# Full-depth score matmuls with zero-padded query halves for differential heads, and the SBUF re-layout that makes room for them

A Trainium2 kernel in raw Bass, reviewed for correctness before it was run.

## The reference

~~~python
import math
import jax, jax.numpy as jnp
from jax import lax
import numpy as np
D_MODEL = 2048
BATCH = 1
SEQ = 256
DEPTH = 1
MEM_LEN = 256
HEAD_DIM = 128
DIFF_HEADS = 8
DIFF_HALF = HEAD_DIM // 2
DIFF_WIDTH = DIFF_HEADS * HEAD_DIM
MOBA_HEADS = 8
MOBA_WIDTH = MOBA_HEADS * HEAD_DIM
D_MIX = DIFF_WIDTH + MOBA_WIDTH
IN_COLS = 3 * DIFF_WIDTH + 3 * MOBA_WIDTH + D_MIX
MOBA_BLOCK = 256
MOBA_TOPK = 3
MOBA_Q_CHUNK = 32
DENSE_Q_BLOCK = 128
MEM_HEADS = 4
MEM_WIDTH = MEM_HEADS * HEAD_DIM
EPS = 1e-6
SPLITS = [DIFF_WIDTH, 2 * DIFF_WIDTH, 3 * DIFF_WIDTH,
          3 * DIFF_WIDTH + MOBA_WIDTH, 3 * DIFF_WIDTH + 2 * MOBA_WIDTH,
          3 * DIFF_WIDTH + 3 * MOBA_WIDTH]
kernel_name = "hybrid_diffattn_moba_gated_memxattn"
def rmsnorm(x, g):
    xf = x.astype(jnp.float32)
    r = lax.rsqrt(jnp.mean(xf * xf, axis=-1, keepdims=True) + EPS)
    return (xf * r).astype(x.dtype) * g
def alibi_slopes(n):
    return jnp.asarray(2.0 ** (-8.0 * np.arange(1, n + 1) / n), dtype=jnp.float32)
def diff_attention(q, k, v, lam, subln_g, lam_init, slopes):
    B, H, S = q.shape[:3]
    nqb = S // DENSE_Q_BLOCK
    scale = DIFF_HALF ** -0.5
    kpos = jnp.arange(S)
    qb = q.reshape(B, H, nqb, DENSE_Q_BLOCK, 2, DIFF_HALF).transpose(2, 0, 1, 3, 4, 5)
    def one_block(args):
        i, qi = args
        qpos = i * DENSE_Q_BLOCK + jnp.arange(DENSE_Q_BLOCK)
        dist = (qpos[:, None] - kpos[None, :]).astype(jnp.float32)
        bias = -slopes[:, None, None] * dist
        logits = jnp.einsum('bhqcd,bhkcd->bhcqk', qi, k).astype(jnp.float32) * scale
        logits = jnp.where(dist >= 0, logits + bias[None, :, None], -jnp.inf)
        p = jax.nn.softmax(logits, axis=-1)
        attn = p[:, :, 0] - lam.astype(jnp.float32) * p[:, :, 1]
        return jnp.einsum('bhqk,bhkd->bhqd', attn.astype(v.dtype), v)
    o = lax.map(one_block, (jnp.arange(nqb), qb))
    o = o.transpose(1, 2, 0, 3, 4).reshape(B, H, S, HEAD_DIM)
    return rmsnorm(o, subln_g) * (1.0 - lam_init)
def moba_attention(q, k, v, slopes):
    B, H, S, D = q.shape
    nb = -(-S // MOBA_BLOCK)
    pad = nb * MOBA_BLOCK - S
    scale = D ** -0.5
    tk = min(MOBA_TOPK, nb)
    kpad = jnp.pad(k, ((0, 0), (0, 0), (0, pad), (0, 0)))
    vpad = jnp.pad(v, ((0, 0), (0, 0), (0, pad), (0, 0)))
    kb = kpad.reshape(B, H, nb, MOBA_BLOCK, D)
    vb = vpad.reshape(B, H, nb, MOBA_BLOCK, D)
    kmean = jnp.mean(kb.astype(jnp.float32), axis=3)
    nqc = S // MOBA_Q_CHUNK
    qc = q.reshape(B, H, nqc, MOBA_Q_CHUNK, D).transpose(2, 0, 1, 3, 4)
    bi = jnp.arange(B)[:, None, None, None]
    hi = jnp.arange(H)[None, :, None, None]
    blk = jnp.arange(MOBA_BLOCK)
    def one_chunk(args):
        i, qi = args
        start = i * MOBA_Q_CHUNK
        cur = start // MOBA_BLOCK
        qpos = start + jnp.arange(MOBA_Q_CHUNK)
        gate = jnp.einsum('bhqd,bhnd->bhqn', qi.astype(jnp.float32), kmean)
        gate = jnp.where(jnp.arange(nb) < cur, gate, -jnp.inf)
        _, idx = lax.top_k(gate, tk)
        valid = idx < cur
        kg = kb[bi, hi, idx]
        vg = vb[bi, hi, idx]
        lg = jnp.einsum('bhqd,bhqjsd->bhqjs', qi, kg).astype(jnp.float32) * scale
        spos = idx[..., None] * MOBA_BLOCK + blk
        gdist = (qpos[None, None, :, None, None] - spos).astype(jnp.float32)
        lg = lg - slopes[None, :, None, None, None] * gdist
        lg = jnp.where(valid[..., None], lg, -jnp.inf).reshape(B, H, MOBA_Q_CHUNK, tk * MOBA_BLOCK)
        own_k = lax.dynamic_slice_in_dim(kpad, cur * MOBA_BLOCK, MOBA_BLOCK, axis=2)
        own_v = lax.dynamic_slice_in_dim(vpad, cur * MOBA_BLOCK, MOBA_BLOCK, axis=2)
        lo = jnp.einsum('bhqd,bhsd->bhqs', qi, own_k).astype(jnp.float32) * scale
        odist = (qpos[:, None] - (cur * MOBA_BLOCK + blk)[None, :]).astype(jnp.float32)
        lo = jnp.where(odist >= 0, lo - slopes[:, None, None] * odist, -jnp.inf)
        p = jax.nn.softmax(jnp.concatenate([lg, lo], axis=-1), axis=-1)
        pg = p[..., :tk * MOBA_BLOCK].reshape(B, H, MOBA_Q_CHUNK, tk, MOBA_BLOCK).astype(v.dtype)
        po = p[..., tk * MOBA_BLOCK:].astype(v.dtype)
        return (jnp.einsum('bhqjs,bhqjsd->bhqd', pg, vg)
                + jnp.einsum('bhqs,bhsd->bhqd', po, own_v))
    o = lax.map(one_chunk, (jnp.arange(nqc), qc))
    return o.transpose(1, 2, 0, 3, 4).reshape(B, H, S, D)
def setup_inputs(seed: int = 0) -> dict:
    key = jax.random.key(seed)
    ks = jax.random.split(key, 16)
    f32 = jnp.float32
    def w(k, shape, fan_in):
        return jax.random.normal(k, shape, f32) * fan_in ** -0.5
    def gain(k, shape):
        return 1.0 + 0.02 * jax.random.normal(k, shape, f32)
    return {
        "x": jax.random.normal(ks[0], (BATCH, SEQ, D_MODEL), f32),
        "mem": jax.random.normal(ks[1], (BATCH, MEM_LEN, D_MODEL), f32),
        "norm_mix_g": gain(ks[2], (DEPTH, D_MODEL)),
        "w_in": w(ks[3], (DEPTH, D_MODEL, IN_COLS), D_MODEL),
        "lambda_q1": 0.1 * jax.random.normal(ks[4], (DEPTH, DIFF_HALF), f32),
        "lambda_k1": 0.1 * jax.random.normal(ks[5], (DEPTH, DIFF_HALF), f32),
        "lambda_q2": 0.1 * jax.random.normal(ks[6], (DEPTH, DIFF_HALF), f32),
        "lambda_k2": 0.1 * jax.random.normal(ks[7], (DEPTH, DIFF_HALF), f32),
        "subln_g": gain(ks[8], (DEPTH, HEAD_DIM)),
        "w_out": w(ks[9], (DEPTH, D_MIX, D_MODEL), D_MIX),
        "norm_mem_g": gain(ks[10], (DEPTH, D_MODEL)),
        "mem_norm_g": gain(ks[11], (DEPTH, D_MODEL)),
        "w_q_mem": w(ks[12], (DEPTH, D_MODEL, MEM_WIDTH), D_MODEL),
        "w_kv_mem": w(ks[13], (DEPTH, D_MODEL, 2 * MEM_WIDTH), D_MODEL),
        "w_o_mem": w(ks[14], (DEPTH, MEM_WIDTH, D_MODEL), MEM_WIDTH),
        "final_g": gain(ks[15], (D_MODEL,)),
    }
def reference(x, mem, norm_mix_g, w_in, lambda_q1, lambda_k1, lambda_q2, lambda_k2,
              subln_g, w_out, norm_mem_g, mem_norm_g, w_q_mem, w_kv_mem, w_o_mem, final_g):
    B, S, _ = x.shape
    M = mem.shape[1]
    diff_slopes = alibi_slopes(DIFF_HEADS)
    moba_slopes = alibi_slopes(MOBA_HEADS)
    for l in range(DEPTH):
        h = rmsnorm(x, norm_mix_g[l])
        proj = jnp.einsum('bsd,de->bse', h, w_in[l])
        dq, dk, dv, mq, mk, mv, gate = jnp.split(proj, SPLITS, axis=-1)
        dq = dq.reshape(B, S, DIFF_HEADS, 2, DIFF_HALF).transpose(0, 2, 1, 3, 4)
        dk = dk.reshape(B, S, DIFF_HEADS, 2, DIFF_HALF).transpose(0, 2, 1, 3, 4)
        dv = dv.reshape(B, S, DIFF_HEADS, HEAD_DIM).transpose(0, 2, 1, 3)
        lam_init = 0.8 - 0.6 * math.exp(-0.3 * l)
        lam = (jnp.exp(jnp.sum(lambda_q1[l].astype(jnp.float32) * lambda_k1[l].astype(jnp.float32)))
               - jnp.exp(jnp.sum(lambda_q2[l].astype(jnp.float32) * lambda_k2[l].astype(jnp.float32)))
               + lam_init)
        d_out = diff_attention(dq, dk, dv, lam, subln_g[l], lam_init, diff_slopes)
        d_out = d_out.transpose(0, 2, 1, 3).reshape(B, S, DIFF_WIDTH)
        mq = mq.reshape(B, S, MOBA_HEADS, HEAD_DIM).transpose(0, 2, 1, 3)
        mk = mk.reshape(B, S, MOBA_HEADS, HEAD_DIM).transpose(0, 2, 1, 3)
        mv = mv.reshape(B, S, MOBA_HEADS, HEAD_DIM).transpose(0, 2, 1, 3)
        m_out = moba_attention(mq, mk, mv, moba_slopes)
        m_out = m_out.transpose(0, 2, 1, 3).reshape(B, S, MOBA_WIDTH)
        y = jnp.concatenate([d_out, m_out], axis=-1) * jax.nn.silu(gate)
        x = x + jnp.einsum('bse,ed->bsd', y, w_out[l])
        h2 = rmsnorm(x, norm_mem_g[l])
        mn = rmsnorm(mem, mem_norm_g[l])
        q = jnp.einsum('bsd,de->bse', h2, w_q_mem[l]).reshape(B, S, MEM_HEADS, HEAD_DIM)
        kv = jnp.einsum('bmd,de->bme', mn, w_kv_mem[l])
        km, vm = jnp.split(kv, 2, axis=-1)
        km = km.reshape(B, M, MEM_HEADS, HEAD_DIM)
        vm = vm.reshape(B, M, MEM_HEADS, HEAD_DIM)
        logits = jnp.einsum('bshd,bmhd->bhsm', q, km).astype(jnp.float32) * HEAD_DIM ** -0.5
        p = jax.nn.softmax(logits, axis=-1).astype(vm.dtype)
        o = jnp.einsum('bhsm,bmhd->bshd', p, vm).reshape(B, S, MEM_WIDTH)
        x = x + jnp.einsum('bse,ed->bsd', o, w_o_mem[l])
    return rmsnorm(x, final_g)
_drawn_inputs = setup_inputs
def setup_inputs(seed=0):
    import zlib
    import numpy as np
    out = dict(_drawn_inputs(seed))
    spreads = {}
    factors = {'norm_mix_g': 4.109,
     'lambda_k1': 5.593,
     'lambda_q2': 5.852,
     'subln_g': 8.0,
     'norm_mem_g': 8.0,
     'mem_norm_g': 8.0,
     'final_g': 2.744}
    for name, (base, spread) in spreads.items():
        noise = np.random.default_rng([zlib.crc32(name.encode()), seed]).standard_normal(out[name].shape)
        drawn = base * np.exp(spread * noise) if base else spread * noise
        out[name] = __import__('jax').numpy.asarray(drawn.astype(out[name].dtype))
    for name, factor in factors.items():
        out[name] = (out[name] * factor).astype(out[name].dtype)
    return out
~~~

## The kernel before

This version passed the check below.

Parts that the change does not touch are left out, as marked.

~~~python
from contextlib import ExitStack
import concourse.bass as bass
from concourse import mybir
F32 = mybir.dt.float32
F32R = mybir.dt.float32r
I32 = mybir.dt.int32
U16 = mybir.dt.uint16
ACT = mybir.ActivationFunctionType
ALU = mybir.AluOpType
AX = mybir.AxisListType
P = 128
SEQ = 256
DM = 2048
NT = SEQ // P
KO = DM // P
COLS = 512
GK = 4
NG = KO // GK
HEADS = 8
PAIRS = 2 * HEADS // 2
KIND_PAIRS = HEADS // 2
HALF_D = P // 2
PAIR_HALVES = 4 * NG
SPLITS = 4
RAW = 8
EPS = 1e-6
LAM_INIT = 0.2
MASKED = -3.0e38
DIFF_SCALE = float(HALF_D) ** -0.5
HEAD_SCALE = float(P) ** -0.5
RSQRT_SEED = float(0x5F3759DF)
RSQRT_STEPS = 10
class Kind:
    def __init__(self, name, maps, scale, first_pair):
        self.name, self.maps, self.scale, self.first_pair = name, maps, scale, first_pair
        self.diff = maps == 2
DIFF = Kind("diff", 2, DIFF_SCALE, 0)
MOBA = Kind("moba", 1, HEAD_SCALE, KIND_PAIRS)
TAIL = ([("out", 0, g) for g in range(3)] + [("out", 1, g) for g in range(3)]
# ... lines 40 to 45 left out
STREAM = [(what, n, g, hf) for what, n, g in TAIL for hf in range(2)] + [
    ("wo", n, 0, hf) for n in range(4) for hf in range(2)]
TURNS = (("mem", 0), ("mem", 1), ("mem", 2), ("mem", 3), ("x1", 0), ("x1", 1), ("x1", 2), ("x1", 3))
TURN_SPLIT = ((12, 13), (14, 15), (16, 17), (20, 21), (23, 24), (27, 28), (33, 34), (39, 39))
TURN_MERGE = (15, 18, 20, 26, 27, 31, 36, 42)
TURN_OUT = (19, 22, 25, 29, 30, 32, 40, 43)
KM_TURN = (44, 45)
PM_TURN_AT = 60
WO_PIECES = (((0, 512, 2), (512, 512, 3), (1024, 512, 4), (1536, 512, 5)),
             ((0, 512, 0), (512, 512, 1), (1024, 512, 6), (1536, 256, 7), (1792, 256, 2)))
X_PARTS = ((0, 256), (256, 512), (512, 1024), (1024, 1536), (1536, 2048))
X_PART_BEFORE = (0, 1, 2, None, 3, None, 4, None)
X_PART_OF = (0, 0, 1, 1, 2, 2, 2, 2, 3, 3, 3, 3, 4, 4, 4, 4)
SINGLE = 5
ROWS_BEHIND = {0: (2,), 1: (3,), 2: (4, 5), 4: (6, 7), 6: (8, 9, 10, 11), 10: (12, 13, 14, 15)}
LAST_PIECE = (1, len(WO_PIECES[1]) - 1)
OUT_DVE = (slice(0, 256), slice(256, 768))
OUT_ACT = (slice(768, 1280), slice(1280, WO_PIECES[1][-1][0]))
OUT_LAST = slice(WO_PIECES[1][-1][0], DM)
WARM_UP = (3, 2)
QK_TURN_AT = 1
Y_TURN_AT = 6
P_TURN_AT = (10, 11)
MEM_LOAD_AT = 14
# ... lines 70 to 73 left out
WINDOW = Slots(6, 10, None, 15)
LAST = Slots(5, 8, 8, 11)
def done_at(what, n, g):
    return TAIL_HALF0 + 2 * (TAIL.index((what, n, g)) + 1)
def wait(engine, semaphore, value):
    if isinstance(value, int) and value <= 0:
        return
    engine.wait_ge(semaphore, value)
def program(nc, x, mem, norm_mix_g, w_in, lambda_q1, lambda_k1, lambda_q2, lambda_k2,
            subln_g, w_out, norm_mem_g, mem_norm_g, w_q_mem, w_kv_mem, w_o_mem, final_g, out):
    with ExitStack() as ctx:
        def sbuf(name, shape, dtype=F32):
            return ctx.enter_context(nc.sbuf_tensor(name, shape, dtype))
        def sem(name):
            return ctx.enter_context(nc.semaphore(name))
        w_raw = sbuf("w_raw", [P, RAW, GK // 2, COLS])
        w_hi = sbuf("w_hi", [P, SPLITS, GK // 2, COLS], F32R)
        w_lo = sbuf("w_lo", [P, SPLITS, GK // 2, COLS], F32R)
        aT = sbuf("aT", [P, KO, 2, SEQ], F32R)
        aT_hi, aT_lo = aT[:, :, 0, :], aT[:, :, 1, :]
        yT_hi = sbuf("yT_hi", [P, KO, SEQ], F32R)
        yT_lo = sbuf("yT_lo", [P, KO, SEQ], F32R)
        cT_hi = sbuf("cT_hi", [P, GK, SEQ], F32R)
        cT_lo = sbuf("cT_lo", [P, GK, SEQ], F32R)
        xs = sbuf("xs", [P, NT, DM])
        mems = sbuf("mems", [P, NT, DM])
        qT_hi = sbuf("qT_hi", [P, 2, SEQ], F32R)
        qT_lo = sbuf("qT_lo", [P, 2, SEQ], F32R)
        kT_parts = sbuf("kT_parts", [P, 2, 2, SEQ], F32R)
        v_sb = sbuf("v_sb", [P, NT, 2 * P])
        probT = sbuf("probT", [P, 2, 3, P])
        r_row = sbuf("r_row", [P, SEQ])
        ones_row = sbuf("ones_row", [1, P])
        alibi = sbuf("alibi", [P, 2, SEQ])
        pool = sbuf("pool", [P, 9 * COLS])
        ident = sbuf("ident", [P, P])
        dist = sbuf("dist", [P, SEQ])
        slopes = sbuf("slopes", [P, 2 * HEADS])
        mix_gain = sbuf("mix_gain", [KO, P])
        gains = sbuf("gains", [2 * KO + 1, P])
        gainsT = sbuf("gainsT", [P, 3 * KO + 1])
        small = sbuf("small", [P, 160])
        wo_hi = yT_hi[:, :, :].rearrange("p k s -> p (k s)").rearrange("p (h k n) -> p h k n", k=GK // 2, n=COLS)
        wo_lo = yT_lo[:, :, :].rearrange("p k s -> p (k s)").rearrange("p (h k n) -> p h k n", k=GK // 2, n=COLS)
        final_gs = w_raw[:, 0:2].rearrange("p h k n -> p (h k n)")
        def carve(tensor, start, *shape):
            size = 1
            for s in shape:
                size *= s
            flat = tensor[:, start:start + size]
            if len(shape) == 1:
                return flat, start + size
            names = "abcd"[:len(shape)]
            view = flat.rearrange(f"p ({' '.join(names)}) -> p {' '.join(names)}",
                                  **{n: s for n, s in zip(names, shape)})
            return view, start + size
        qkT_sb, at = carve(pool, 0, 4, SEQ)
        gate_sb, at = carve(pool, at, NT, 2 * P)
        sig_sb, at = carve(pool, at, NT, 2 * P)
        prob_sb, at = carve(pool, at, 2, 2, SEQ + P)
        y_sb, at = carve(pool, at, NT, 2 * P)
        junk, at = carve(pool, at, COLS)
        assert at <= 9 * COLS
        r_rows = y_sb[:, :, 0:P]
        junk_row, _ = carve(pool, 0, DM)
        lam_in, _ = carve(pool, DM, 4, HALF_D)
        lam_prod, _ = carve(pool, DM + 4 * HALF_D, 2, HALF_D)
        qm_sb, at = carve(pool, 0, NT, COLS)
        km_sb, at = carve(pool, at, NT, COLS)
        vm_sb = qm_sb
        qmT_sb, at = carve(pool, at, 4, SEQ)
        kmT_sb, at = carve(pool, at, 4, SEQ)
        assert at <= 8 * COLS
        mem_flat = mems[:, :, :].rearrange("p t d -> p (t d)")
        km_planes, _ = carve(pool, 0, NT, COLS)
        km_planesT, _ = carve(pool, 4 * COLS, NT, COLS)
        pm_sb, at = carve(mem_flat, 0, NT, 4, SEQ)
        pmT_sb, at = carve(mem_flat, at, NT, 4, 2, P)
        pm_planes, _ = carve(pool, 0, NT, 2, COLS)
        pm_planesT, _ = carve(pool, 4 * COLS, NT, 2, COLS)
        result = mems
        prob_planes, at = carve(mem_flat, 0, 2, SEQ + P)
        prob_planes = prob_planes.bitcast(U16)
        probT_planes, at = carve(mem_flat, at, 2, SEQ + P)
        probT_planes = probT_planes.bitcast(U16)
        qk_planes, at = carve(mem_flat, at, NT, COLS)
        qk_planes = qk_planes.bitcast(U16)
        qkT_planes, at = carve(mem_flat, at, NT, COLS)
        qkT_planes = qkT_planes.bitcast(U16)
        y_planes, at = carve(mem_flat, at, NT, 2 * P)
        y_planes = y_planes.bitcast(U16)
        assert at <= NT * DM
        block_planes, block_planesT = [], []
        for b in range(2):
# ... lines 168 to 221 left out
        ps = ctx.enter_context(nc.psum_tensor("ps", [P, 8, COLS], F32))
# ... lines 223 to 263 left out
        r_row_ready = sem("r_row_ready")
        qk_planes_ready = sem("qk_planes_ready")
        qk_turned = [sem("qk_turned0"), sem("qk_turned1")]
        qk_merged = sem("qk_merged")
        k_scaled = sem("k_scaled")
        y_planes_ready = sem("y_planes_ready")
        y_turned = sem("y_turned")
        y_merged = sem("y_merged")
        alibi_ready = sem("alibi_ready")
        gate_ready = sem("gate_ready")
        v_ready = sem("v_ready")
        silu_steps = sem("silu_steps")
        qkT_hi_ready = sem("qkT_hi_ready")
        qkT_ready = sem("qkT_ready")
        scores_made = sem("scores_made")
        logits_ready = sem("logits_ready")
        max_ready = sem("max_ready")
        exp_ready = sem("exp_ready")
        mix_steps = sem("mix_steps")
        attn_ready = sem("attn_ready")
        planes_ready = sem("planes_ready")
        planes_turned = [sem("planes_turned0"), sem("planes_turned1")]
        probT_ready = sem("probT_ready")
        pv_made = sem("pv_made")
        o_summed = sem("o_summed")
        y_steps = {"diff": sem("y_steps_diff"), "moba": sem("y_steps_moba")}
        y_ready = sem("y_ready")
        yT_made = sem("yT_made")
# ... lines 292 to 328 left out
        in_slabs = w_in[0].rearrange("(h k p) (s c) -> h p k s c", k=GK // 2, p=P, c=HEADS * P)
        tail_groups = {"out": w_out[0].rearrange(rows, k=GK // 2, p=P),
                       "qm": w_q_mem[0].rearrange(rows, k=GK // 2, p=P),
                       "km": w_kv_mem[0].rearrange(rows, k=GK // 2, p=P),
                       "vm": w_kv_mem[0].rearrange(rows, k=GK // 2, p=P),
                       "wo": w_o_mem[0].rearrange(rows, k=GK // 2, p=P)}
        x_tiles = x[0].rearrange("(t p) d -> p t d", p=P)
        mem_tiles = mem[0].rearrange("(t p) d -> p t d", p=P)
        out_tiles = out[0].rearrange("(t p) d -> p t d", p=P)
        kT_rows = kT_parts[:, :, :, :].rearrange("p u r s -> p (u r) s")
        def qm_rows(g, hf):
            if g == 1:
                return kT_rows[:, 2 * hf:2 * hf + 2], (qT_hi, qT_lo)[hf], 0
            if g == 0:
                return cT_hi, cT_lo, 2 * hf
            return yT_hi, yT_lo, (g - 2) * GK + 2 * hf
        def merged_rows(b):
            source, n = TURNS[b]
            return mems[:, :, n * COLS:(n + 1) * COLS] if source == "mem" else block_planes[b % 2]
        def turn_operands(b, k):
            source, n = TURNS[b]
            rows_k = merged_rows(b)[:, :, k * P:(k + 1) * P]
            if source == "x1":
                his, los, at_k = qm_rows(n, k // 2)
                hi, lo = his[:, at_k + k % 2], los[:, at_k + k % 2]
            else:
                hi, lo = aT_hi[:, GK * n + k], aT_lo[:, GK * n + k]
            gain = {"x1": KO, "mem": 2 * KO}[source] + GK * n + k
            by_tile = "p (t q) -> p t q"
            return rows_k, hi.rearrange(by_tile, q=P), lo.rearrange(by_tile, q=P), gainsT[:, gain:gain + 1]
        def omT_banks(t):
            return ps[:, 4:8, 0:P] if t == 0 else ps[:, 1, :].rearrange("p (h q) -> p h q", q=P)
        block = ctx.enter_context(nc.Block())
        @block.sync
        def _(sp):
            SLABS = {("diff", 0): (0, 1), ("diff", 1): (2, 6), ("moba", 0): (3, 4), ("moba", 1): (5, 7)}
            def load_pair_half(kind, pair, local, n):
                wait(sp, lo_made, PAIR_HALVES * pair + n - RAW + 1)
                for part, slab in enumerate(SLABS[kind.name, n // (2 * NG)]):
                    sp.dma_start(w_raw[:, n % RAW, :, part * 2 * P:(part + 1) * 2 * P],
                                 in_slabs[n % (2 * NG)][:, :, slab, bass.ds(2 * P * local, 2 * P)]
                                 ).then_inc(half_loaded[n % RAW], 16)
# ... lines 371 to 373 left out
            def turn_probabilities(a, u):
                sp.wait_ge(planes_ready, 2 * a + u + 1)
                sp.nop(nofuse=True)
                sp.dma_start_transpose(probT_planes[:, u].rearrange("p (i q) -> p i q", q=P), prob_planes[:, u]
                                       ).then_inc(planes_turned[u], 16)
# ... lines 379 to 383 left out
            def turn_y(a):
                sp.wait_ge(y_planes_ready, a + 1)
                sp.nop(nofuse=True)
                sp.dma_start_transpose(yT_planes.rearrange("p t c -> p (t c)").rearrange("p (i q) -> p i q", q=P),
                                       y_planes.rearrange("p t c -> p (t c)")).then_inc(y_turned, 16)
            def turns(n, j, y_too=True):
                if n == QK_TURN_AT:
                    for t in range(NT):
# ... lines 392 to 461 left out
                sp.dma_start(out_tiles[:, 1, cols], result[:, 1, cols]).then_inc(out_stored, 16)
            sp.wait_ge(out_stored, 16 * 6)
        CONSTS = 2 + 2 * HEADS
        @block.gpsimd
        def _(pool_e):
            pool_e.memset(ident[:, :], 0.0).then_inc(ident_ready, 1)
            pool_e.memset(warm, 0.0).then_inc(warm_ready, 1)
            pool_e.iota(dist[:, :], pattern=[[1, SEQ]], base=-P, channel_multiplier=-1,
                        allow_small_or_imprecise_dtypes=True).then_inc(consts_ready, 1)
            pool_e.wait_ge(ident_ready, 1)
            pool_e.affine_select(out=ident[:, :], in_=ident[:, :], compare_op=ALU.not_equal, fill=1.0,
                                 base=0, pattern=[[-1, P]], channel_multiplier=1).then_inc(ident_ready, 1)
            pool_e.wait_ge(consts_ready, 1)
            pool_e.affine_select(out=dist[:, :], in_=dist[:, :], compare_op=ALU.is_ge, fill=MASKED,
                                 base=P, pattern=[[-1, SEQ]], channel_multiplier=1).then_inc(consts_ready, 1)
            for h in range(HEADS):
                for kind in range(2):
                    pool_e.memset(slopes[:, kind * HEADS + h:kind * HEADS + h + 1],
                                  2.0 ** (-8.0 * (h + 1) / HEADS)).then_inc(consts_ready, 1)
            pool_e.memset(ones_row[:, :], 1.0).then_inc(ones_ready, 1)
        @block.tensor
        def _(pe):
            def last_values_half(half, slot, hi, lo, k0):
                pe.wait_ge(lo_made, half + 1)
                for t in range(NT):
                    tok = slice(t * P, (t + 1) * P)
                    acc = ps[:, 2 + t, :]
                    for k in range(GK // 2):
                        pe.matmul(acc, hi[:, k0 + k, tok], w_hi[:, slot, k], start=False, stop=False)
                        pe.matmul(acc, hi[:, k0 + k, tok], w_lo[:, slot, k], start=False, stop=False)
                        m = pe.matmul(acc, lo[:, k0 + k, tok], w_hi[:, slot, k], start=False, stop=k == GK // 2 - 1)
                    m.then_inc((vm_first_done, half_done)[t], 1)
            def half_group(half, slot, banks, hi, lo, k0, first, last):
                wait(pe, lo_made, half + 1)
                for k in range(GK // 2):
                    for t in range(NT):
                        tok = slice(t * P, (t + 1) * P)
                        acc = ps[:, banks[t], :]
                        pe.matmul(acc, hi[:, k0 + k, tok], w_hi[:, slot, k], start=first and k == 0, stop=False)
                        pe.matmul(acc, hi[:, k0 + k, tok], w_lo[:, slot, k], start=False, stop=False)
                        m = pe.matmul(acc, lo[:, k0 + k, tok], w_hi[:, slot, k], start=False,
                                      stop=last and k == GK // 2 - 1)
# ... lines 504 to 517 left out
            def first_half_group(n):
                slot = n % SPLITS
                for i in range(GK // 2):
                    k = 2 * n + i
                    first, last = k == 0, k == KO - 1
                    pe.wait_ge(rows_hi, k + 1)
                    pe.wait_ge(k_hi if i == 0 and n < SINGLE else hi_made, n + 1)
                    for t in range(NT):
                        pe.matmul(ps[:, t, :], aT_hi[:, k, t * P:(t + 1) * P], w_hi[:, slot, i],
                                  start=first, stop=False)
                    pe.wait_ge(rows_lo, k + 1)
                    for t in range(NT):
                        pe.matmul(ps[:, t, :], aT_lo[:, k, t * P:(t + 1) * P], w_hi[:, slot, i],
                                  start=False, stop=False)
                    pe.wait_ge(k_lo if i == 0 and n < SINGLE else lo_made, n + 1)
                    for t in range(NT):
                        m = pe.matmul(ps[:, t, :], aT_hi[:, k, t * P:(t + 1) * P], w_lo[:, slot, i],
                                      start=False, stop=last)
                    if i == 1:
                        m.then_inc(half_done, 1)
                    for later in ROWS_BEHIND.get(k, ()):
                        transpose_rows(later)
                    if k == 1:
                        transpose_gains()
            def attend_scores(n, a, kind):
                if n == 13:
                    pe.wait_ge(qkT_ready, 2 * a + 2)
                    wait(pe, y_ready, a)
                    for u in range(2):
                        parts = [slice(c * HALF_D, (c + 1) * HALF_D) if kind.diff else slice(0, P)
                                 for c in range(kind.maps)]
                        for lhs, rhs, first, last in ((qT_hi, 0, True, False), (qT_hi, 1, False, False),
                                                      (qT_lo, 0, False, True)):
                            for c, part in enumerate(parts):
                                pe.matmul(ps[:, 4 + 2 * u + c, 0:SEQ], lhs[part, u, P:SEQ], kT_parts[part, u, rhs],
                                          start=first, stop=last)
                        for c, part in enumerate(parts):
                            pe.matmul(ps[:, 4 + 2 * u + c, SEQ:2 * SEQ], qT_hi[part, u, 0:P],
                                      kT_parts[part, u, :, 0:P], start=True, stop=False)
                        for c, part in enumerate(parts):
                            m = pe.matmul(ps[:, 4 + 2 * u + c, SEQ + P:2 * SEQ], qT_lo[part, u, 0:P],
                                          kT_parts[part, u, 0, 0:P], start=False, stop=True)
                        m.then_inc(scores_made, 1)
            def attend_values(n, a, slots):
                if n == slots.values:
                    pe.wait_ge(v_ready, 2 * a + 2)
                    for u in range(2):
                        pe.wait_ge(probT_ready, 2 * a + u + 1)
                        head = slice(u * P, (u + 1) * P)
                        for t, i, kt in ((0, 2, 0), (1, 0, 0), (1, 1, 1)):
                            m = pe.matmul(ps[:, 4 + u, t * P:(t + 1) * P], probT[:, u, i], v_sb[:, kt, head],
                                          start=kt == 0, stop=kt == t)
                        m.then_inc(pv_made, 1)
                if n == slots.yT_made:
# ... lines 572 to 576 left out
                    m.then_inc(yT_made, 1)
            def pair_window(j, kind, first=False):
                for n in range(PAIR_HALVES):
                    within = n % (2 * NG)
# ... lines 581 to 606 left out
            pe.wait_ge(mix_gain_loaded, 16)
            pe.transpose(ps[:, 3, 0:KO], mix_gain[:, :], ident[0:KO, 0:KO]).then_inc(gainsT_made, 1)
            transpose_rows(0)
            transpose_rows(1)
# ... lines 611 to 719 left out
        def _(act):
            def split_hi(half, i, turn, tail=False):
                act.wait_ge(half_loaded[i % RAW], 32 * (turn + i // RAW + 1))
                raw = w_raw[:, i % RAW]
                if tail and i in range(WO_HALF0, WO_HALF0 + SPLITS):
                    act.activation(wo_hi[:, i - WO_HALF0], raw, ACT.Copy).then_inc(hi_made, 1)
                    return
                behind = 2 * SPLITS if tail and i >= WO_HALF0 else SPLITS
                wait(act, half_done, half - behind + 1)
                act.activation(w_hi[:, i % SPLITS], raw, ACT.Copy).then_inc(hi_made, 1)
            def rows_out_hi(k):
                act.wait_ge(rows_made, k + 1)
                act.activation(aT_hi[:, k], ps[:, 4 + k % 4, 0:SEQ], ACT.Identity, scale=gainsT[:, k:k + 1]
                               ).then_inc(rows_hi, 1)
            def first_split_hi(n):
                for i in range(GK // 2):
# ... lines 736 to 739 left out
                    else:
                        act.wait_ge(half_loaded[n], 32)
                    act.activation(w_hi[:, n % SPLITS, i], w_raw[:, n, i], ACT.Copy).then_inc((k_hi, hi_made)[i], 1)
            def split_turn(b, t):
                source, n = TURNS[b]
# ... lines 745 to 793 left out
            def merge_y(a):
                act.wait_ge(y_turned, 16 * a + 16)
                act.nop(nofuse=True)
                for t in range(NT):
                    act.activation(yT_sb[:, :, t * P:(t + 1) * P].bitcast(U16)
                                   .rearrange("p u (q h) -> p h u q", h=2),
                                   yT_planes[:, t].rearrange("p (h u q) -> p h u q", h=2, q=P), ACT.Copy
                                   ).then_inc(y_merged, 1)
            def alibi_pair(a):
# ... lines 803 to 808 left out
            def attend_scores(n, a, kind):
                if n == 8:
                    act.wait_ge(half_done, PAIR_HALVES * a + PAIR_HALVES // 2)
                    for t in range(NT):
                        act.activation(qk_planes[:, t].rearrange("p (h c) -> p h c", h=2),
                                       ps[:, t, :].bitcast(U16).rearrange("p (c h) -> p h c", h=2), ACT.Copy
                                       ).then_inc(qk_planes_ready, 1)
                if n == 9:
                    alibi_pair(a)
                if n in (10, 11):
                    merge_qk(a, n - 10)
                if n == 12:
                    act.wait_ge(qk_merged, 2 * a + 2)
                    act.activation(qT_hi[:, :, :], qkT_sb[:, 0:2], ACT.Copy).then_inc(qkT_hi_ready, 1)
                    act.wait_ge(k_scaled, a + 1)
                    act.activation(kT_parts[:, :, 0, :], qkT_sb[:, 2:4], ACT.Copy).then_inc(qkT_hi_ready, 1)
                if n == 15:
                    exponentials(a, 0, kind)
            def exponentials(a, u, kind):
                act.wait_ge(max_ready, 2 * a + u + 1)
                for c in range(kind.maps):
                    for t in (1, 0):
                        cols = slice(0, SEQ) if t == 1 else slice(SEQ, SEQ + P)
                        m = act.activation(prob_sb[:, u, c, cols], prob_sb[:, u, c, cols], ACT.Exp,
                                           bias=neg_max[:, u, t, c:c + 1], accum_out=exp_sum[:, c, u, t:t + 1])
                m.then_inc(exp_ready, 1)
            def attend_values(n, a, kind, slots):
                if n == 0:
                    exponentials(a, 1, kind)
                if n in (1, 2):
                    u = n - 1
                    if kind.diff:
                        act.wait_ge(attn_ready, 2 * (a - kind.first_pair) + u + 1)
                    else:
                        act.wait_ge(exp_ready, 2 * a + u + 1)
                    act.activation(prob_planes[:, u].rearrange("p (h c) -> p h c", h=2),
                                   prob_sb[:, u, 0, :].bitcast(U16).rearrange("p (c h) -> p h c", h=2), ACT.Copy
                                   ).then_inc(planes_ready, 1)
                if n in (2, 3):
# ... lines 848 to 876 left out
            def pair_window(j, before, kind):
                for n in range(PAIR_HALVES):
                    split_hi(PAIR_HALVES * j + n + 2, n + 2, 2 * j)
                    attend_values(n, j - 1, before, WINDOW)
                    attend_scores(n, j, kind)
            act.dma_start(mix_gain[:, :], norm_mix_g[0].rearrange("(k p) -> k p", p=P)).then_inc(mix_gain_loaded, 16)
            act.wait_ge(warm_ready, 1)
            act.activation(warm, warm, ACT.Exp).then_inc(warm_ready, 1)
            for row, vec in ((0, norm_mem_g), (KO, mem_norm_g)):
                act.dma_start(gains[row:row + KO, :], vec[0].rearrange("(k p) -> k p", p=P)).then_inc(gains_loaded, 16)
            act.dma_start(gains[2 * KO:2 * KO + 1, :], subln_g).then_inc(gains_loaded, 16)
            act.wait_ge(gainsT_ready, 1)
            def sum_squares(t, part):
                loaded = range(3) if part == 0 else range(3, len(X_PARTS))
                for n in loaded:
                    act.wait_ge(x_loaded[n], 16)
                cols = slice(part * DM // 2, (part + 1) * DM // 2)
                act.activation(junk_row[:, 0:DM // 2], xs[:, t, cols], ACT.Square,
                               accum_out=x_sq2[:, t, part:part + 1]).then_inc(x_summed, 1)
                act.wait_ge(x_summed, 2 * part + t + 1)
            for n in range(SINGLE):
                first_split_hi(n)
            split_hi(5, 5, 0)
            rows_out_hi(10)
            split_hi(6, 6, 0)
            rows_out_hi(11)
            split_hi(7, 7, 0)
            rows_out_hi(12)
            sum_squares(0, 0)
            rows_out_hi(13)
            split_hi(8, 8, 0)
            rows_out_hi(14)
            sum_squares(1, 0)
            rows_out_hi(15)
            split_hi(9, 9, 0)
            for n in range(2 * NG, PAIR_HALVES):
                split_hi(n + 2, n + 2, 0)
                if n == 8:
                    sum_squares(0, 1)
                    sum_squares(1, 1)
                if n == 9:
                    act.wait_ge(lam_dots, 2)
                    act.activation(lam_exp[0:1, :], lam_dot[0:1, :], ACT.Exp).then_inc(lam_exps, 1)
                attend_scores(n, 0, DIFF)
            act.wait_ge(r_x_ready, 1)
            with act.Fori(1, KIND_PAIRS) as j:
                pair_window(j, DIFF, DIFF)
            pair_window(KIND_PAIRS, DIFF, MOBA)
            with act.Fori(KIND_PAIRS + 1, PAIRS) as j:
                pair_window(j, MOBA, MOBA)
            for i in range(2 * len(TAIL)):
                split_hi(TAIL_HALF0 + i + 2, i + 2, 2 * PAIRS, True)
                if i <= LAST.yT:
                    attend_values(i, PAIRS - 1, MOBA, LAST)
# ... lines 931 to 980 left out
            for t in range(NT):
                act.wait_ge(omT_made, t + 1)
                act.activation(cT_hi[:, :, t * P:(t + 1) * P],
                               omT_banks(t), ACT.Copy).then_inc(omT_hi_ready, 1)
                for i in ((1, 2), (3,))[t]:
                    split_hi(TAIL_HALF0 + WO_HALF0 + SPLITS + i, WO_HALF0 + SPLITS + i, 2 * PAIRS, True)
# ... lines 987 to 1009 left out
        def _(dve):
            def split_lo(half, i, tail=False):
                over_yT = tail and i in range(WO_HALF0, WO_HALF0 + SPLITS)
                hi = wo_hi[:, i - WO_HALF0] if over_yT else w_hi[:, i % SPLITS]
                lo = wo_lo[:, i - WO_HALF0] if over_yT else w_lo[:, i % SPLITS]
                dve.wait_ge(hi_made, half + 1)
                dve.tensor_tensor(lo, w_raw[:, i % RAW], hi.bitcast(F32), ALU.subtract).then_inc(lo_made, 1)
            def rows_out_lo(k):
                dve.wait_ge(rows_hi, k + 1)
                dve.scalar_tensor_tensor(aT_lo[:, k], ps[:, 4 + k % 4, 0:SEQ], gainsT[:, k:k + 1],
                                         aT_hi[:, k].bitcast(F32), ALU.mult, ALU.subtract).then_inc(rows_lo, 1)
            def first_split_lo(n):
                for i in range(GK // 2):
                    rows_out_lo(2 * n + i)
                    dve.wait_ge((k_hi, hi_made)[i], n + 1)
                    dve.tensor_tensor(w_lo[:, n % SPLITS, i], w_raw[:, n, i], w_hi[:, n % SPLITS, i].bitcast(F32),
                                      ALU.subtract).then_inc((k_lo, lo_made)[i], 1)
            def merge_turn(b):
                for t in range(NT):
# ... lines 1029 to 1052 left out
            def silu_piece(a, i):
                t, half = i // 2, slice((i % 2) * P, (i % 2 + 1) * P)
                dve.wait_ge(gate_ready, 2 * a + t + 1)
                s, gate = sig_sb[:, t, half], gate_sb[:, t, half]
                dve.tensor_scalar(s, s, 1.0, None, ALU.add).then_inc(silu_steps, 1)
                dve.wait_ge(silu_steps, 12 * a + 3 * i + 1)
                dve.reciprocal(s, s).then_inc(silu_steps, 1)
                dve.wait_ge(silu_steps, 12 * a + 3 * i + 2)
                dve.tensor_tensor(gate, gate, s, ALU.mult).then_inc(silu_steps, 1)
            def attend_scores(n, a, kind):
                local = a - kind.first_pair
                if n == 12:
                    dve.wait_ge(qk_merged, 2 * a + 2)
                    dve.tensor_tensor(qkT_sb[:, 2:4], qkT_sb[:, 2:4],
                                      r_row[:, :].unsqueeze(1).to_broadcast([P, 2, SEQ]), ALU.mult
                                      ).then_inc(k_scaled, 1)
                    for i, (hi, lo) in enumerate(((qT_hi[:, :, :], qT_lo[:, :, :]),
                                                  (kT_parts[:, :, 0, :], kT_parts[:, :, 1, :]))):
                        dve.wait_ge(qkT_hi_ready, 2 * a + i + 1)
                        dve.tensor_tensor(lo, qkT_sb[:, 2 * i:2 * i + 2], hi.bitcast(F32), ALU.subtract
                                          ).then_inc(qkT_ready, 1)
                if n in (14, 15):
                    u = n - 14
                    r = r_q[kind.name]
                    dve.wait_ge(scores_made, 2 * a + u + 1)
                    dve.wait_ge(alibi_ready, 2 * a + u + 1)
                    banks = ps[:, 4 + 2 * u:4 + 2 * u + kind.maps, :]
                    tile0 = prob_sb[:, u, 0:kind.maps, SEQ:SEQ + P]
                    for t, cols, d in ((0, slice(SEQ, SEQ + P), slice(P, SEQ)), (1, slice(0, SEQ), slice(0, SEQ))):
                        bias = alibi[:, u, d].unsqueeze(1).to_broadcast([P, kind.maps, cols.stop - cols.start])
                        dve.scalar_tensor_tensor(prob_sb[:, u, 0:kind.maps, cols], banks[:, :, cols], r[:, t:t + 1],
                                                 bias, ALU.mult, ALU.add).then_inc(logits_ready, 1)
                    dve.wait_ge(logits_ready, 6 * a + 3 * u + 1)
                    dve.scalar_tensor_tensor(tile0, banks[:, :, SEQ + P:2 * SEQ], r[:, 0:1], tile0,
                                             ALU.mult, ALU.add).then_inc(logits_ready, 1)
                    for i, (t, cols) in enumerate(((1, slice(0, SEQ)), (0, slice(SEQ, SEQ + P)))):
                        dve.wait_ge(logits_ready, 6 * a + 3 * u + i + 2)
                        m = dve.tensor_reduce(neg_max[:, u, t, 0:kind.maps], prob_sb[:, u, 0:kind.maps, cols],
                                              axis=AX.X, op=ALU.max, negate=True)
                    m.then_inc(max_ready, 1)
            def attend_values(n, a, kind, slots):
                local = a - kind.first_pair
                if n in (0, 1) and kind.diff:
                    u = n
                    dve.wait_ge(exp_ready, 2 * a + u + 1)
# ... lines 1098 to 1176 left out
            dve.wait_ge(gainsT_made, 1)
            dve.tensor_copy(gainsT[:, 0:KO], ps[:, 3, 0:KO]).then_inc(gainsT_ready, 1)
            dve.wait_ge(gainsT_ready, 1)
            for n in range(SINGLE):
# ... lines 1181 to 1189 left out
            dve.wait_ge(gainsT_made, 2)
            dve.tensor_copy(gainsT[:, KO:3 * KO + 1], ps[:, 2, 0:2 * KO + 1]).then_inc(gainsT_ready, 1)
            dve.wait_ge(gainsT_ready, 2)
            dve.tensor_scalar(sub_gain, gainsT[:, 3 * KO:3 * KO + 1], 1.0 - LAM_INIT, None, ALU.mult
# ... lines 1194 to 1197 left out
            for n in range(2 * NG, PAIR_HALVES):
# ... lines 1199 to 1224 left out
                if n == 11:
                    dve.wait_ge(r_row_made, 1)
                    dve.wait_ge(lam_made, 1)
                    dve.tensor_copy(r_row[:, :], ps[:, 6, 0:SEQ]).then_inc(r_row_ready, 1)
                    dve.tensor_copy(neg_lam, ps[:, 6, SEQ:SEQ + 1]).then_inc(r_row_ready, 1)
                    dve.wait_ge(r_row_ready, 2)
# ... lines 1231 to 1296 left out
            for t in range(NT):
                dve.wait_ge(omT_hi_ready, t + 1)
                tok = slice(t * P, (t + 1) * P)
                dve.tensor_tensor(cT_lo[:, :, tok], omT_banks(t),
                                  cT_hi[:, :, tok].bitcast(F32), ALU.subtract).then_inc(omT_ready, 1)
                if t == 0:
                    i = WO_HALF0 + SPLITS + 1
# ... lines 1304 to 1355 left out
_INS = ["x", "mem", "norm_mix_g", "w_in", "lambda_q1", "lambda_k1", "lambda_q2", "lambda_k2",
        "subln_g", "w_out", "norm_mem_g", "mem_norm_g", "w_q_mem", "w_kv_mem", "w_o_mem", "final_g"]
def kernel(**inputs):
# ... lines 1359 to 1363 left out
    for name in _INS:
        a = np.ascontiguousarray(inputs[name])
        arrays[f"in_{name}"] = a
        args.append(nc.dram_tensor(f"in_{name}", a.shape, mybir.dt.from_np(a.dtype), kind="ExternalInput").ap())
    out = nc.dram_tensor("out", (1, SEQ, DM), F32, kind="ExternalOutput").ap()
# ... lines 1369 to 1372 left out
~~~

## The change

Each differential head has two score maps, previously computed as 64-row matmuls over the two partition halves of `qT` and `kT_parts`. The query tensors now carry a map axis: map `c` holds its own 64 rows and zeros elsewhere, so every score matmul contracts over all 128 partitions. GpSimd clears both query tensors once at the start, and ACT and DVE then refresh only the live rows for each pair. To pay for the larger tensors, `pool` shrinks by 512 columns, `junk` becomes a view of `probT`, and `mix_gain` becomes a view of `r_row`.

~~~diff
--- before.py
+++ after.py
@@ -96,21 +96,20 @@
         cT_hi = sbuf("cT_hi", [P, GK, SEQ], F32R)
         cT_lo = sbuf("cT_lo", [P, GK, SEQ], F32R)
         xs = sbuf("xs", [P, NT, DM])
         mems = sbuf("mems", [P, NT, DM])
-        qT_hi = sbuf("qT_hi", [P, 2, SEQ], F32R)
-        qT_lo = sbuf("qT_lo", [P, 2, SEQ], F32R)
+        qT_hi = sbuf("qT_hi", [P, 2, 2, SEQ], F32R)
+        qT_lo = sbuf("qT_lo", [P, 2, 2, SEQ], F32R)
         kT_parts = sbuf("kT_parts", [P, 2, 2, SEQ], F32R)
         v_sb = sbuf("v_sb", [P, NT, 2 * P])
         probT = sbuf("probT", [P, 2, 3, P])
         r_row = sbuf("r_row", [P, SEQ])
         ones_row = sbuf("ones_row", [1, P])
         alibi = sbuf("alibi", [P, 2, SEQ])
-        pool = sbuf("pool", [P, 9 * COLS])
+        pool = sbuf("pool", [P, 8 * COLS])
         ident = sbuf("ident", [P, P])
         dist = sbuf("dist", [P, SEQ])
         slopes = sbuf("slopes", [P, 2 * HEADS])
-        mix_gain = sbuf("mix_gain", [KO, P])
         gains = sbuf("gains", [2 * KO + 1, P])
         gainsT = sbuf("gainsT", [P, 3 * KO + 1])
         small = sbuf("small", [P, 160])
         wo_hi = yT_hi[:, :, :].rearrange("p k s -> p (k s)").rearrange("p (h k n) -> p h k n", k=GK // 2, n=COLS)
@@ -131,11 +130,12 @@
         gate_sb, at = carve(pool, at, NT, 2 * P)
         sig_sb, at = carve(pool, at, NT, 2 * P)
         prob_sb, at = carve(pool, at, 2, 2, SEQ + P)
         y_sb, at = carve(pool, at, NT, 2 * P)
-        junk, at = carve(pool, at, COLS)
-        assert at <= 9 * COLS
+        assert at <= 8 * COLS
+        junk = probT[:, :, :, :].rearrange("p u i q -> p (u i q)")[:, 0:COLS]
         r_rows = y_sb[:, :, 0:P]
+        mix_gain = r_row[0:KO, P:2 * P]
         junk_row, _ = carve(pool, 0, DM)
         lam_in, _ = carve(pool, DM, 4, HALF_D)
         lam_prod, _ = carve(pool, DM + 4 * HALF_D, 2, HALF_D)
         qm_sb, at = carve(pool, 0, NT, COLS)
@@ -272,8 +272,9 @@
         alibi_ready = sem("alibi_ready")
         gate_ready = sem("gate_ready")
         v_ready = sem("v_ready")
         silu_steps = sem("silu_steps")
+        q_zeroed = sem("q_zeroed")
         qkT_hi_ready = sem("qkT_hi_ready")
         qkT_ready = sem("qkT_ready")
         scores_made = sem("scores_made")
         logits_ready = sem("logits_ready")
@@ -337,15 +338,17 @@
         out_tiles = out[0].rearrange("(t p) d -> p t d", p=P)
         kT_rows = kT_parts[:, :, :, :].rearrange("p u r s -> p (u r) s")
         def qm_rows(g, hf):
             if g == 1:
-                return kT_rows[:, 2 * hf:2 * hf + 2], (qT_hi, qT_lo)[hf], 0
+                return kT_rows[:, 2 * hf:2 * hf + 2], (qT_hi[:, 0], qT_lo[:, 0])[hf], 0
             if g == 0:
                 return cT_hi, cT_lo, 2 * hf
             return yT_hi, yT_lo, (g - 2) * GK + 2 * hf
         def merged_rows(b):
             source, n = TURNS[b]
             return mems[:, :, n * COLS:(n + 1) * COLS] if source == "mem" else block_planes[b % 2]
+        def q_parts(kind):
+            return [slice(c * HALF_D, (c + 1) * HALF_D) for c in range(2)] if kind.diff else [slice(0, P)]
         def turn_operands(b, k):
             source, n = TURNS[b]
             rows_k = merged_rows(b)[:, :, k * P:(k + 1) * P]
             if source == "x1":
@@ -470,8 +473,10 @@
                         allow_small_or_imprecise_dtypes=True).then_inc(consts_ready, 1)
             pool_e.wait_ge(ident_ready, 1)
             pool_e.affine_select(out=ident[:, :], in_=ident[:, :], compare_op=ALU.not_equal, fill=1.0,
                                  base=0, pattern=[[-1, P]], channel_multiplier=1).then_inc(ident_ready, 1)
+            for q in (qT_hi, qT_lo):
+                pool_e.memset(q[:, :, :, :].bitcast(F32), 0.0).then_inc(q_zeroed, 1)
             pool_e.wait_ge(consts_ready, 1)
             pool_e.affine_select(out=dist[:, :], in_=dist[:, :], compare_op=ALU.is_ge, fill=MASKED,
                                  base=P, pattern=[[-1, SEQ]], channel_multiplier=1).then_inc(consts_ready, 1)
             for h in range(HEADS):
@@ -543,21 +548,19 @@
                 if n == 13:
                     pe.wait_ge(qkT_ready, 2 * a + 2)
                     wait(pe, y_ready, a)
                     for u in range(2):
-                        parts = [slice(c * HALF_D, (c + 1) * HALF_D) if kind.diff else slice(0, P)
-                                 for c in range(kind.maps)]
                         for lhs, rhs, first, last in ((qT_hi, 0, True, False), (qT_hi, 1, False, False),
                                                       (qT_lo, 0, False, True)):
-                            for c, part in enumerate(parts):
-                                pe.matmul(ps[:, 4 + 2 * u + c, 0:SEQ], lhs[part, u, P:SEQ], kT_parts[part, u, rhs],
+                            for c in range(kind.maps):
+                                pe.matmul(ps[:, 4 + 2 * u + c, 0:SEQ], lhs[:, c, u, P:SEQ], kT_parts[:, u, rhs],
                                           start=first, stop=last)
-                        for c, part in enumerate(parts):
-                            pe.matmul(ps[:, 4 + 2 * u + c, SEQ:2 * SEQ], qT_hi[part, u, 0:P],
-                                      kT_parts[part, u, :, 0:P], start=True, stop=False)
-                        for c, part in enumerate(parts):
-                            m = pe.matmul(ps[:, 4 + 2 * u + c, SEQ + P:2 * SEQ], qT_lo[part, u, 0:P],
-                                          kT_parts[part, u, 0, 0:P], start=False, stop=True)
+                        for c in range(kind.maps):
+                            pe.matmul(ps[:, 4 + 2 * u + c, SEQ:2 * SEQ], qT_hi[:, c, u, 0:P],
+                                      kT_parts[:, u, :, 0:P], start=True, stop=False)
+                        for c in range(kind.maps):
+                            m = pe.matmul(ps[:, 4 + 2 * u + c, SEQ + P:2 * SEQ], qT_lo[:, c, u, 0:P],
+                                          kT_parts[:, u, 0, 0:P], start=False, stop=True)
                         m.then_inc(scores_made, 1)
             def attend_values(n, a, slots):
                 if n == slots.values:
                     pe.wait_ge(v_ready, 2 * a + 2)
@@ -818,9 +821,11 @@
                 if n in (10, 11):
                     merge_qk(a, n - 10)
                 if n == 12:
                     act.wait_ge(qk_merged, 2 * a + 2)
-                    act.activation(qT_hi[:, :, :], qkT_sb[:, 0:2], ACT.Copy).then_inc(qkT_hi_ready, 1)
+                    for c, part in enumerate(q_parts(kind)):
+                        m = act.activation(qT_hi[part, c], qkT_sb[part, 0:2], ACT.Copy)
+                    m.then_inc(qkT_hi_ready, 1)
                     act.wait_ge(k_scaled, a + 1)
                     act.activation(kT_parts[:, :, 0, :], qkT_sb[:, 2:4], ACT.Copy).then_inc(qkT_hi_ready, 1)
                 if n == 15:
                     exponentials(a, 0, kind)
@@ -908,8 +913,9 @@
             rows_out_hi(14)
             sum_squares(1, 0)
             rows_out_hi(15)
             split_hi(9, 9, 0)
+            act.wait_ge(q_zeroed, 2)
             for n in range(2 * NG, PAIR_HALVES):
                 split_hi(n + 2, n + 2, 0)
                 if n == 8:
                     sum_squares(0, 1)
@@ -1065,13 +1071,15 @@
                     dve.wait_ge(qk_merged, 2 * a + 2)
                     dve.tensor_tensor(qkT_sb[:, 2:4], qkT_sb[:, 2:4],
                                       r_row[:, :].unsqueeze(1).to_broadcast([P, 2, SEQ]), ALU.mult
                                       ).then_inc(k_scaled, 1)
-                    for i, (hi, lo) in enumerate(((qT_hi[:, :, :], qT_lo[:, :, :]),
-                                                  (kT_parts[:, :, 0, :], kT_parts[:, :, 1, :]))):
-                        dve.wait_ge(qkT_hi_ready, 2 * a + i + 1)
-                        dve.tensor_tensor(lo, qkT_sb[:, 2 * i:2 * i + 2], hi.bitcast(F32), ALU.subtract
-                                          ).then_inc(qkT_ready, 1)
+                    dve.wait_ge(qkT_hi_ready, 2 * a + 1)
+                    for c, part in enumerate(q_parts(kind)):
+                        m = dve.tensor_tensor(qT_lo[part, c], qkT_sb[part, 0:2], qT_hi[part, c].bitcast(F32), ALU.subtract)
+                    m.then_inc(qkT_ready, 1)
+                    dve.wait_ge(qkT_hi_ready, 2 * a + 2)
+                    dve.tensor_tensor(kT_parts[:, :, 1, :], qkT_sb[:, 2:4], kT_parts[:, :, 0, :].bitcast(F32), ALU.subtract
+                                      ).then_inc(qkT_ready, 1)
                 if n in (14, 15):
                     u = n - 14
                     r = r_q[kind.name]
                     dve.wait_ge(scores_made, 2 * a + u + 1)
~~~

## The check

The check is the build for the chip, then a run in the instruction-level simulator with its race detector on. The run must end, and the outputs must be finite and agree with the reference within bounds. The ways it can end:

A. it passes
B. a data race: two accesses to the same memory (SBUF, PSUM or DRAM) that nothing orders, a PSUM bank conflict among them
C. a semaphore race: a wait that different increments can meet, or an increment or clear that is not ordered with a wait and can change what the wait sees
D. deadlock or hang: instructions wait on each other for ever, whether the build finds the cycle, the simulator stops, or the run times out
E. NaN or inf turns up in an output or on the way
F. wrong values: finite, but they differ from the reference by more than the check allows
G. a read of memory that was never written or still holds another tile's data, or an access out of bounds
H. the build refuses the kernel: no space, an operand or instruction that the hardware rules do not allow, or a check of the builder such as low-precision accumulation
I. the chip stops the program with an error

## The review, before the run

**Zero padding, values.** For DIFF, `q_parts` gives rows 0:64 to `c=0` and rows 64:128 to `c=1`. The complementary rows are written only by the memset. `kT_parts[:, u, rhs]` holds both halves stacked, so 128-row contraction with zeros equals the old 64-row product. K is finite, so zero times K adds nothing. Pairs 0–3 are DIFF and 4–7 are MOBA. MOBA overwrites all of `c=0` and reads only `c=0`, and no DIFF pair follows. The tail view `qT_hi[:, 0]` is `[P, 2, SEQ]`, the shape `qm_rows` returned before.

**Zero padding, order.** Pool increments `q_zeroed` twice. ACT waits `act.wait_ge(q_zeroed, 2)` before the loop whose `n == 12` first writes `qT_hi`. DVE writes `qT_lo` only after `qkT_hi_ready`, and PE reads after `qkT_ready`, so both are behind the memsets transitively. The semaphore has one producer and no reset.

**Counts.** `qkT_hi_ready` still gains two per pair: the last query copy and the key copy. `qkT_ready` also gains two, against PE's `2 * a + 2`. For DIFF only the second of two copies increments, so the first relies on in-order completion. `exponentials` already relied on this through `m.then_inc(exp_ready, 1)`.

**Reuse across trips.** ACT rewrites `qT_hi` for pair a+1 at `n == 12`. At `n == 0` it has waited on `max_ready` for pair a, u=1, which DVE raises after `scores_made` reaches 2a+2. DVE waits on `scores_made` itself. PE is therefore finished with both tensors.

**PSUM.** Banks `4 + 2 * u + c` and the start flags are unchanged. The second `start=True` clears bits but not data, as the Trainium skill's "PSUM — Partial Sum Buffer" states. The finished columns 0:256 survive.

**Operands.** ACT and DVE work on partitions 0:64 and 64:128. Both DVE inputs start on the same partition, so the different-quadrant hazard does not arise.

**`mix_gain` over `r_row`.** The DMA lands, PE transposes after `mix_gain_loaded`, and DVE waits on `gainsT_made`. DVE overwrites `r_row` only at `n == 11`. No visible earlier access touches columns 128:256.

**`junk` over `probT`.** The view takes 512 of 768 columns: all of u=0 plus the first block of u=1. Its uses are in omitted lines.
- A sub-norm square would follow `pv_made`, after PE has read that head's probabilities. Only a u=0 square reaching column 384 or beyond could meet PE still reading u=1.
- The next pair's `probT` depends on `max_ready` or `attn_ready`, which follow DVE's earlier work.
- In the tail, ACT's first memory split, slot 12 in `TURN_SPLIT`, comes after `LAST.yT`, slot 11. The x1 sums need the last pair's `yT`, so they also follow its value matmuls.

**Space.** The visible allocations total 212,356 bytes per partition. The Trainium skill's "SBUF — State Buffer" gives about 208 KiB usable. That leaves a few hundred bytes, so it fits unless omitted lines allocate more. The remaining pool carve is 2+1+1+3+1 = 8 `COLS`, exactly the new size. The visible tail views also end within 8 `COLS`.

**Dtype.** `q[:, :, :, :].bitcast(F32)` memsets memory that float32r matmuls read. Zero is exact in either format, so values are safe. A build rule that every producer of a float32r operand must write float32r would refuse it. Nothing shown states such a rule.

**Least trust.** The float32r memset against the build's checks comes first. The hidden uses of `junk` come second.

Chances: A 68%, B 9%, C 1%, D 1%, E 1%, F 3%, G 2%, H 14%, I 1%.

Forecast: A.

## The result

The version passed the check.

## An earlier try

An earlier version of this change failed with a data race:

~~~text
RaceCondition: Serialization hazard (Pool instruction with Q7 core 4 writing SBUF partitions 64-79 then Pool instruction with Q7 core 0 writing SBUF partitions 64-79): the earlier instruction is Pool instruction #9 and engine Pool is only synchronized with Pool instructions through #5 when the current instruction issues; two Q7 cores both reading, or both writing, the same 16 SBUF partitions at the same time can corrupt data and hang the Pool engine (seen on trn2 hardware). Make the Pool engine wait for the earlier instruction's completion before it issues the current one.
Earlier instruction:
I-920 :  PL TensorScalarAffineSelect out=[dt.float32@ident_set:[[128, 128], [1, 128]]] in=[R[Pool_val_1065353216_921], dt.float32@ident_set:[[128, 128], [1, 128]]] base=0 pattern=[[-1, 128]] channel_multiplier=1 compare_op=AluOpType.not_equal fill_value=nan  update:S[ident_ready]++1
Current instruction:
I-923 :  PL Memset out=[dt.float32@qT_hi_set+65536:[[1024, 64], [1, 512]]] mode=Const constant=0  update:S[q_zeroed]++1
~~~

From that version to this one:

~~~diff
--- before.py
+++ after.py
@@ -469,20 +469,19 @@
         def _(pool_e):
             pool_e.memset(ident[:, :], 0.0).then_inc(ident_ready, 1)
             pool_e.memset(warm, 0.0).then_inc(warm_ready, 1)
             pool_e.iota(dist[:, :], pattern=[[1, SEQ]], base=-P, channel_multiplier=-1,
                         allow_small_or_imprecise_dtypes=True).then_inc(consts_ready, 1)
             pool_e.wait_ge(ident_ready, 1)
             pool_e.affine_select(out=ident[:, :], in_=ident[:, :], compare_op=ALU.not_equal, fill=1.0,
                                  base=0, pattern=[[-1, P]], channel_multiplier=1).then_inc(ident_ready, 1)
             for q in (qT_hi, qT_lo):
-                pool_e.memset(q[HALF_D:P, 0].bitcast(F32), 0.0).then_inc(q_zeroed, 1)
-                pool_e.memset(q[0:HALF_D, 1].bitcast(F32), 0.0).then_inc(q_zeroed, 1)
+                pool_e.memset(q[:, :, :, :].bitcast(F32), 0.0).then_inc(q_zeroed, 1)
             pool_e.wait_ge(consts_ready, 1)
             pool_e.affine_select(out=dist[:, :], in_=dist[:, :], compare_op=ALU.is_ge, fill=MASKED,
                                  base=P, pattern=[[-1, SEQ]], channel_multiplier=1).then_inc(consts_ready, 1)
             for h in range(HEADS):
                 for kind in range(2):
                     pool_e.memset(slopes[:, kind * HEADS + h:kind * HEADS + h + 1],
                                   2.0 ** (-8.0 * (h + 1) / HEADS)).then_inc(consts_ready, 1)
             pool_e.memset(ones_row[:, :], 1.0).then_inc(ones_ready, 1)
         @block.tensor
@@ -909,19 +908,19 @@
             split_hi(7, 7, 0)
             rows_out_hi(12)
             sum_squares(0, 0)
             rows_out_hi(13)
             split_hi(8, 8, 0)
             rows_out_hi(14)
             sum_squares(1, 0)
             rows_out_hi(15)
             split_hi(9, 9, 0)
-            act.wait_ge(q_zeroed, 4)
+            act.wait_ge(q_zeroed, 2)
             for n in range(2 * NG, PAIR_HALVES):
                 split_hi(n + 2, n + 2, 0)
                 if n == 8:
                     sum_squares(0, 1)
                     sum_squares(1, 1)
                 if n == 9:
                     act.wait_ge(lam_dots, 2)
                     act.activation(lam_exp[0:1, :], lam_dot[0:1, :], ACT.Exp).then_inc(lam_exps, 1)
                 attend_scores(n, 0, DIFF)
~~~

## Which parts matter

Each of these was run through the same check:

- the change without its part at lines 547 to 822 (from `parts = [slice(c * HALF_D, (c + 1) * HALF_D) if kind.diff else slice(0`) of the kernel before: was refused by the build ("IndexError: slice (Some(128), Some(256), None) for dimension 2 is out of range [0, 2] for [128, 2, 2, 256] /   line 487, in program: @block.tensor /   line 617, in _: pair_window(0, DIFF, True)")
- the change without its part at lines 912 to 1073 (from `for n in range(2 * NG, PAIR_HALVES):`) of the kernel before: was refused by the build ("AssertionError: tensor_tensor free size mismatch: AP[0] has 1024 elements per partition, AP[1] has 512 elements per partition /   line 1374, in kernel: program(nc, *args, out) /   line 1014, in program: @block.vector")

## Why

**Pool against Pool.** This is the place that has already failed once. The GpSimd block issues `pool_e.affine_select(out=ident[:, :], ...)` over 128 partitions, then the two memsets, with no wait between them.

In the earlier try the first memset was `pool_e.memset(q[HALF_D:P, 0].bitcast(F32), 0.0)`, 64 partitions starting at partition 64. The tool reported "Q7 core 4 writing SBUF partitions 64-79 then Pool instruction with Q7 core 0 writing SBUF partitions 64-79". By that message, core 0 served the first 16 partitions of the memset, while core 4 had served the same partitions for the select. The two instructions write different tensors, `ident` and `qT_hi`. What they shared was the partition group, reached from two cores with no completion wait.

The Trainium skill's page "GPSIMD Engine Reference" says that consecutive Pool instructions are not a barrier between the cores.

The passing version writes `pool_e.memset(q[:, :, :, :].bitcast(F32), 0.0)`. It spans all 128 partitions, as do the selects, the iota on `dist` and the `slopes` memsets. Each core therefore stays on its own 16 partitions, and the select and the memsets write different tensors. The price is clearing live rows that are rewritten anyway. Going back to half ranges would bring the report back. A wait on `ident_ready` at 2 before the half-range memsets is the kind of cure the message asks for, but it was not run. The later full-range select on `dist` might then have needed a wait of its own (not run).

**Pool against ACT, DVE and PE.** Because the memset now covers live rows too, a late memset would erase query data. Two increments meet `act.wait_ge(q_zeroed, 2)`, which ACT executes before the loop holding its first write to `qT_hi`. DVE writes `qT_lo` after `qkT_hi_ready`, and PE reads after `qkT_ready`. The threshold moved from 4 to 2 along with the number of memsets. Leaving it at 4 would have left ACT waiting for increments that never come (not run).

**Values.** For a DIFF pair, `q_parts` lets map 0 write rows 0:64 and map 1 rows 64:128, so the other rows keep their zeros. A 128-row product then equals the old 64-row one. MOBA overwrites all of map 0, but no DIFF pair follows it.

**Reuse.** DVE waits for `scores_made` at 2a+2 before `max_ready` reaches 2a+2. ACT waits for that in `exponentials(a, 1, kind)` before pair a+1 reaches `n == 12`. PE has finished reading by then.

**Layout.** The two runs with a part left out were refused by the build. With the old score matmuls, `P:SEQ` fell on a dimension of size 2. With the old DVE subtract, the output had 1024 elements per partition against 512. They show that the score matmuls and the DVE subtract cannot keep their old form with the new shape. They say nothing about ordering, since the build stopped first.

**Space.** The visible tensors add up to 212,356 bytes per partition, and the build accepted them. Keeping `pool` at nine `COLS` would add 2,048 bytes and exceed the review's limit of about 208 KiB (not run).

**Not settled.** The uses of `junk`, now inside `probT`, are in omitted lines. The pass shows that no reported race or wrong value came of it, not which line orders it. Whether the `q_zeroed` wait is indispensable was not isolated by any run.

## On a chip

The pass leaves open whether, on a chip, the increment on the last of two query copies also covers the first, since `m.then_inc(qkT_hi_ready, 1)` sits only on the last; this rests on the code, and nothing shown settles it for ACT. It also shows no timing, so the gain from 128-row score matmuls is unmeasured.

## The review in hindsight

The forecast was right. The steps that carried it hold: the zero rows kept by `q_parts`, the two increments against `act.wait_ge(q_zeroed, 2)`, and the chain from `scores_made` through `max_ready` to the next pair's writes.

There is one real gap. Under "Zero padding, order" the review checks Pool against ACT, DVE and PE and concludes that "both are behind the memsets transitively". It never checks Pool against Pool, the one place where an earlier try raced. The code shows both halves of that question: no wait stands between the `ident` select and the memset loop, and the memset takes `q[:, :, :, :]`, the same full partition range as its neighbours. That second fact closes the suspicion, and the review passed over it.

The place named for least trust, the float32r tensor cleared through `bitcast(F32)`, was a fair question. The earlier try already used that bitcast and got past the build to the race detector.

## What to carry to other kernels

When new GpSimd instructions are added, compare each one's partition range with that of the Pool instructions issued before or after it with no completion wait between them. A range starting at partition 64 can put another Q7 core on partitions that an earlier full-range instruction is still writing, even in a different tensor. Covering all 128 partitions passed here; where two cores meet on the same 16 partitions, the tool message asks for a wait. When the number of producers changes, change the semaphore threshold with it.
